# A change to a kernel

A Trainium2 kernel in Tile. Each change is traced through the code before it is run; then its result is given, and at the end why.

## The reference

~~~python
import jax, jax.numpy as jnp
from jax import lax
import numpy as np
D_MODEL = 1024
BATCH = 1
SEQ = 512
DEPTH = 1
HEAD_DIM = 64
MOBA_HEADS = 8
SB_HEADS = 8
MOBA_WIDTH = MOBA_HEADS * HEAD_DIM
SB_WIDTH = SB_HEADS * HEAD_DIM
MOBA_BLOCK = 256
MOBA_TOPK = 3
MOBA_QCHUNK = 64
SB_QBLOCK = 128
ROPE_THETA = 10000.0
D_FF = 2816
CONV_WIDTH = 3
N_BRANCHES = 2
RMS_EPS = 1e-6
NEG = -1e30
IN_SIZES = (MOBA_WIDTH, MOBA_WIDTH, MOBA_WIDTH, SB_WIDTH, SB_WIDTH, SB_WIDTH, N_BRANCHES * D_MODEL)
IN_COLS = sum(IN_SIZES)
IN_SPLITS = tuple(int(s) for s in np.cumsum(IN_SIZES)[:-1])
kernel_name = "hybrid_moba_stickbreaking_convglu"
def rms_norm(x, g):
    xf = x.astype(jnp.float32)
    y = xf * lax.rsqrt(jnp.mean(xf * xf, axis=-1, keepdims=True) + RMS_EPS)
    return (y * g.astype(jnp.float32)).astype(x.dtype)
def to_heads(t, n_heads):
    b, s, _ = t.shape
    return t.reshape(b, s, n_heads, HEAD_DIM).transpose(0, 2, 1, 3)
def from_heads(t):
    b, h, s, d = t.shape
    return t.transpose(0, 2, 1, 3).reshape(b, s, h * d)
def rope(t, pos):
    half = HEAD_DIM // 2
    inv = ROPE_THETA ** (-jnp.arange(half, dtype=jnp.float32) / half)
    ang = pos[:, None] * inv[None, :]
    cos, sin = jnp.cos(ang), jnp.sin(ang)
    tf = t.astype(jnp.float32)
    t1, t2 = tf[..., :half], tf[..., half:]
    out = jnp.concatenate([t1 * cos - t2 * sin, t2 * cos + t1 * sin], axis=-1)
    return out.astype(t.dtype)
def moba_attention(q, k, v):
    b, h, s, d = q.shape
    nb = -(-s // MOBA_BLOCK)
    pad = nb * MOBA_BLOCK - s
    kp = jnp.pad(k, ((0, 0), (0, 0), (0, pad), (0, 0)))
    vp = jnp.pad(v, ((0, 0), (0, 0), (0, pad), (0, 0)))
    k_blk = kp.reshape(b, h, nb, MOBA_BLOCK, d)
    v_blk = vp.reshape(b, h, nb, MOBA_BLOCK, d)
    k_mean = jnp.mean(k_blk.astype(jnp.float32), axis=3)
    gate = jnp.einsum('bhtd,bhnd->bhtn', q.astype(jnp.float32), k_mean)
    q_block = jnp.arange(s) // MOBA_BLOCK
    past = jnp.arange(nb)[None, :] < q_block[:, None]
    gate = jnp.where(past, gate, NEG)
    n_sel = min(MOBA_TOPK, nb)
    _, idx = lax.top_k(gate, n_sel)
    nc = s // MOBA_QCHUNK
    q_c = q.reshape(b, h, nc, MOBA_QCHUNK, d).transpose(2, 0, 1, 3, 4)
    idx_c = idx.reshape(b, h, nc, MOBA_QCHUNK, n_sel).transpose(2, 0, 1, 3, 4)
    scale = HEAD_DIM ** -0.5
    gather = jax.vmap(jax.vmap(lambda blocks, ids: blocks[ids]))
    def chunk(args):
        c, qc, ic = args
        blk = (c * MOBA_QCHUNK) // MOBA_BLOCK
        t = c * MOBA_QCHUNK + jnp.arange(MOBA_QCHUNK)
        k_own = lax.dynamic_index_in_dim(k_blk, blk, axis=2, keepdims=False)
        v_own = lax.dynamic_index_in_dim(v_blk, blk, axis=2, keepdims=False)
        s_own = jnp.einsum('bhqd,bhkd->bhqk', qc, k_own, preferred_element_type=jnp.float32) * scale
        kpos = blk * MOBA_BLOCK + jnp.arange(MOBA_BLOCK)
        s_own = jnp.where(kpos[None, :] <= t[:, None], s_own, NEG)
        k_sel = gather(k_blk, ic)
        v_sel = gather(v_blk, ic)
        s_sel = jnp.einsum('bhqd,bhqnkd->bhqnk', qc, k_sel, preferred_element_type=jnp.float32) * scale
        valid = jnp.arange(n_sel) < blk
        s_sel = jnp.where(valid[:, None], s_sel, NEG)
        logits = jnp.concatenate([s_own, s_sel.reshape(b, h, MOBA_QCHUNK, n_sel * MOBA_BLOCK)], axis=-1)
        p = jax.nn.softmax(logits, axis=-1)
        p_own = p[..., :MOBA_BLOCK].astype(v.dtype)
        p_sel = p[..., MOBA_BLOCK:].reshape(b, h, MOBA_QCHUNK, n_sel, MOBA_BLOCK).astype(v.dtype)
        return (jnp.einsum('bhqk,bhkd->bhqd', p_own, v_own)
                + jnp.einsum('bhqnk,bhqnkd->bhqd', p_sel, v_sel))
    out = lax.map(chunk, (jnp.arange(nc), q_c, idx_c))
    return out.transpose(1, 2, 0, 3, 4).reshape(b, h, s, d)
def stick_breaking_attention(q, k, v):
    b, h, s, d = q.shape
    nc = s // SB_QBLOCK
    q_c = q.reshape(b, h, nc, SB_QBLOCK, d).transpose(2, 0, 1, 3, 4)
    spos = jnp.arange(s)
    scale = HEAD_DIM ** -0.5
    def block(args):
        c, qc = args
        t = c * SB_QBLOCK + jnp.arange(SB_QBLOCK)
        z = jnp.einsum('bhqd,bhkd->bhqk', qc, k, preferred_element_type=jnp.float32) * scale
        causal = spos[None, :] < t[:, None]
        log_1m = jnp.where(causal, -jax.nn.softplus(z), 0.0)
        after = lax.cumsum(log_1m, axis=3, reverse=True) - log_1m
        a = jnp.where(causal, jnp.exp(jax.nn.log_sigmoid(z) + after), 0.0)
        return jnp.einsum('bhqk,bhkd->bhqd', a.astype(v.dtype), v)
    out = lax.map(block, (jnp.arange(nc), q_c))
    return out.transpose(1, 2, 0, 3, 4).reshape(b, h, s, d)
def causal_depthwise_conv(u, w, bias):
    s = u.shape[1]
    up = jnp.pad(u, ((0, 0), (CONV_WIDTH - 1, 0), (0, 0)))
    out = up[:, 0:s] * w[0]
    for i in range(1, CONV_WIDTH):
        out = out + up[:, i:i + s] * w[i]
    return out + bias
def setup_inputs(seed: int = 0) -> dict:
    key = jax.random.key(seed)
    ks = jax.random.split(key, 14)
    f32 = jnp.float32
    nrm = lambda k, shape, fan: jax.random.normal(k, shape, f32) * (fan ** -0.5)
    return {
        "x": jax.random.normal(ks[0], (BATCH, SEQ, D_MODEL), f32),
        "g_mix": 1.0 + 0.01 * jax.random.normal(ks[1], (DEPTH, D_MODEL), f32),
        "w_in": nrm(ks[2], (DEPTH, D_MODEL, IN_COLS), D_MODEL),
        "b_gate": 0.01 * jax.random.normal(ks[3], (DEPTH, N_BRANCHES * D_MODEL), f32),
        "w_branch_a": nrm(ks[4], (DEPTH, MOBA_WIDTH, D_MODEL), MOBA_WIDTH),
        "w_branch_b": nrm(ks[5], (DEPTH, SB_WIDTH, D_MODEL), SB_WIDTH),
        "w_out": nrm(ks[6], (DEPTH, D_MODEL, D_MODEL), D_MODEL),
        "g_ffn": 1.0 + 0.01 * jax.random.normal(ks[7], (DEPTH, D_MODEL), f32),
        "w_up": nrm(ks[8], (DEPTH, D_MODEL, 2 * D_FF), D_MODEL),
        "conv_w": nrm(ks[9], (DEPTH, CONV_WIDTH, 2 * D_FF), CONV_WIDTH),
        "conv_b": 0.01 * jax.random.normal(ks[10], (DEPTH, 2 * D_FF), f32),
        "w_down": nrm(ks[11], (DEPTH, D_FF, D_MODEL), D_FF),
        "g_final": 1.0 + 0.01 * jax.random.normal(ks[12], (D_MODEL,), f32),
    }
def reference(x, g_mix, w_in, b_gate, w_branch_a, w_branch_b, w_out, g_ffn, w_up, conv_w, conv_b, w_down, g_final):
    b, s, _ = x.shape
    pos = jnp.arange(s, dtype=jnp.float32)
    for layer in range(DEPTH):
        h = rms_norm(x, g_mix[layer])
        proj = h @ w_in[layer]
        qa, ka, va, qb, kb, vb, gates = jnp.split(proj, IN_SPLITS, axis=-1)
        qa = rope(to_heads(qa, MOBA_HEADS), pos)
        ka = rope(to_heads(ka, MOBA_HEADS), pos)
        ya = from_heads(moba_attention(qa, ka, to_heads(va, MOBA_HEADS)))
        yb = from_heads(stick_breaking_attention(to_heads(qb, SB_HEADS), to_heads(kb, SB_HEADS),
                                                 to_heads(vb, SB_HEADS)))
        g = jax.nn.sigmoid(gates + b_gate[layer]).reshape(b, s, N_BRANCHES, D_MODEL)
        merged = g[:, :, 0] * (ya @ w_branch_a[layer]) + g[:, :, 1] * (yb @ w_branch_b[layer])
        x = x + merged @ w_out[layer]
        h = rms_norm(x, g_ffn[layer])
        u = causal_depthwise_conv(h @ w_up[layer], conv_w[layer], conv_b[layer])
        u_gate, u_val = jnp.split(u, 2, axis=-1)
        x = x + (jax.nn.silu(u_gate) * u_val) @ w_down[layer]
    return rms_norm(x, g_final)
_drawn_inputs = setup_inputs
def setup_inputs(seed=0):
    import zlib
    import numpy as np
    out = dict(_drawn_inputs(seed))
    spreads = {}
    factors = {'g_mix': 8.0, 'b_gate': 30.934, 'g_ffn': 32.687, 'conv_b': 32.635, 'g_final': 33.324}
    for name, (base, spread) in spreads.items():
        noise = np.random.default_rng([zlib.crc32(name.encode()), seed]).standard_normal(out[name].shape)
        drawn = base * np.exp(spread * noise) if base else spread * noise
        out[name] = __import__('jax').numpy.asarray(drawn.astype(out[name].dtype))
    for name, factor in factors.items():
        out[name] = (out[name] * factor).astype(out[name].dtype)
    return out
~~~

## The kernel

This version passes the check below. Parts that the changes do not touch are left out, as marked.

~~~python
from contextlib import ExitStack
import numpy as np
import concourse.bass as bass
import concourse.tile as tile
from concourse import mybir
from concourse._compat import with_exitstack
from concourse.masks import make_identity
F32 = mybir.dt.float32
F32R = mybir.dt.float32r
BF = mybir.dt.bfloat16
AF = mybir.ActivationFunctionType
OP = mybir.AluOpType
AX = mybir.AxisListType
PSUM = bass.MemoryType.PSUM
S = 512
D = 1024
KT = D // 128
QT = S // 128
FF = 2816
FT = FF // 128
EPS = 1e-6
# ... lines 22 to 35 stand in the diff
def trunk_layer(ctx: ExitStack, tc: tile.TileContext, x: bass.AP, xT: bass.AP, w: bass.AP, vec: bass.AP,
                gfin: bass.AP, trig: bass.AP, out: bass.AP):
    nc = tc.nc
    def pool(stack, name, bufs, space=None, side=None):
        kw = {}
        if space is not None:
            kw["space"] = space
        if side is not None:
            kw["side"] = side
        return stack.enter_context(tc.tile_pool(name=name, bufs=bufs, reuse_waits="tile", **kw))
    ctx.enter_context(tc.manual_schedule(engines={mybir.EngineType.PE}))
    consts = pool(ctx, "consts", 1)
    wraw = pool(ctx, "wraw", 5)
    wsp = pool(ctx, "wsp", 3)
    def wload(key, pieces=1, eng=None):
        raw = wraw.tile([128, 1024], F32, name="raw")
        hi = wsp.tile([128, 1024], F32R, name="whi")
        lo = wsp.tile([128, 1024], F32R, name="wlo")
        n = 1024 // pieces
        for i in range(pieces):
            sl = slice(i * n, (i + 1) * n)
            (eng if eng is not None and i == 0 else nc.sync).dma_start(raw[:, sl], w[WIDX[key]][:, sl])
            if eng is not None and i == 0:
                nc.scalar.preload_act_table_set("sqrt_and_others")
        for i in range(pieces):
            sl = slice(i * n, (i + 1) * n)
            nc.scalar.activation(hi[:, sl], raw[:, sl], AF.Copy)
            nc.vector.tensor_sub(lo[:, sl], raw[:, sl], hi[:, sl].bitcast(F32))
        return hi, lo
# ... lines 65 to 146 left out
    for k in range(KT):
# ... lines 148 to 169 left out
        for n, (i, j) in enumerate(((0, 0), (0, 1), (1, 0))):
            if k == KT - 1 and n == 2:
                r1 = rstd_cols(ssq, pmm, "mm", "n1")
# ... lines 173 to 187 left out
    bcast_rows(r1, pmm, "mm", rb)
    def vproj_a():
        vps.extend(pmm.tile([128, S], F32, name="mm") for _ in range(2))
        vproj_steps((0, 1), (2, 3), wva)
        vproj_steps(range(2, KT), range(QT))
        ps = vps
        for t in range(QT):
            if t % 2:
                nc.scalar.activation(va[:, t], ps[t], AF.Copy, scale=r1[:, t:t + 1])
# ... lines 197 to 217 stand in the diff
                for i in group:
                    nc.gpsimd.dma_start(usum[i], flat(("ui", i, 0), 2), max_dma_last_dim=8192)
                for i in group:
                    adds(usum[i][0:2], flat(("ui", i, 2), 1))
                for i in group:
                    adds(usum[i][3], usum[i][0])
                for i in group:
                    adds(usum[i][2], usum[i][3])
        sums_of(MIXED)
# ... lines 227 to 236 left out
    def proj(key, use):
        wt = wload(key)
# ... lines 239 to 245 left out
    def vproj_b(g):
        wt = tuple(wload(("vb", g, h)) for h in range(2))
        for t in range(QT):
# ... lines 249 to 256 left out
            if t % 2:
                dst = vb[:, t - 1:t + 1, g * 256:(g + 1) * 256]
# ... lines 259 to 267 left out
    def split_out(hl, o):
        act = nc.scalar.activation(hl[:, 0], o, AF.Copy)
        return act, nc.vector.tensor_sub(hl[:, 1], o, hl[:, 0].bitcast(F32))
# ... lines 271 to 312 left out
    def scores(br, pairs, seg):
        scs = [psc.tile([128, 2, 512], F32, name="sc") for _ in pairs]
        if br == "a":
# ... lines 316 to 321 left out
            for qt, o, n in seg:
                for i in range(2):
                    for m, (c, d) in enumerate(((0, 0), (0, 1), (1, 0))):
                        for h in range(4):
                            r0 = h * 32
# ... lines 327 to 331 left out
        for p, sc in zip(pairs, scs):
            for qt, o, n in seg:
                for m, (c, d) in enumerate(((0, 0), (0, 1), (1, 0))):
                    for h in range(2):
                        q, k, r0 = stk[br, p][h]
# ... lines 337 to 355 left out
    def weights_b(sc, seg):
# ... lines 357 to 366 left out
        for j, (qt, o, n) in enumerate(seg):
            r0 = o + j
# ... lines 369 to 435 left out
    def gates(i):
        pend[i] = []
        def use(b, ps):
# ... lines 439 to 441 left out
            pend[i].append(g)
# ... lines 443 to 456 left out
    gsig = pool(ysta, "gsig", 6, side="right")
    attend("b", (0, 1), GAPS_B)
    attend("b", (2, 3), GAPS_B)
    fill(1000)
# ... lines 461 to 485 stand in the diff
    oxa = [oxp.tile([128, 2, 4, 256], F32R, name=f"oa{j}") for j in range(HP)]
    oxb = [oxp.tile([128, 3, 256], F32, name=f"ob{j}") for j in range(HP)]
    x1d = pool(ctx, "x1d", 1, bass.MemoryType.DRAM)
    x1D = [x1d.tile([128, D], F32, name=f"x1D{t}") for t in range(QT)]
    tst = ExitStack()
    mtp = pool(tst, "mtp", 1)
    psp = pool(tst, "psp", 1)
    ulo = {i: wdr.tile([128, 2, 512], F32R, name=f"ulo{i}") for i in AHEAD}
    ahead = list(AHEAD)
    def both(q):
        return q.rearrange("h p c -> p h c")
    def split_ahead():
# ... lines 498 to 509 stand in the diff
            fillers.append(gates(i))
            fill(1000)
        wab = wload(("ab", i))
        g = pend[i]
        for b, br in enumerate("ab"):
            ps = pmm.tile([128, S], F32, name="mm")
            for p in range(4):
                mm3(ps, blk(wab, b * 4 + p), (yhl[br, p][:, 0], yhl[br, p][:, 1]), p == 0, p == 3)
            nc.vector.tensor_mul(g[b], g[b], ps)
# ... lines 519 to 529 stand in the diff
    psB = ExitStack()
    po = pool(psB, "po", 1, PSUM)
    def bank(n):
        return po.tile([128, 512], F32, name=f"b{n}")
    oq = {n: [bank(2 * i + t) for t in range(2)] for i, n in enumerate(("c22", "c12", "c21", "c11"))}
# ... lines 535 to 538 left out
    ocb = pool(ost, "ocb", 1, side="right")
    osp = pool(ost, "osp", 4, side="right")
    t2 = [ocb.tile([128, 512], F32, name=f"ot{j}") for j in range(HP)]
# ... lines 542 to 546 left out
    def rload(key):
        raw = wraw.tile([128, 1024], F32, name="raw")
        nc.sync.dma_start(raw, w[WIDX[key]])
        return raw
    splits = []
    def split_in(p, raw):
        lo = p.tile([128, 1024], F32R, name="wlo")
        hi = p.tile([128, 1024], F32R, name="whi")
        splits.append((nc.scalar.activation(hi, raw, AF.Copy), nc.vector.tensor_sub(lo, raw, hi.bitcast(F32))))
        return hi, lo
# ... lines 557 to 560 left out
    def first_pass(cq, j, n, xa, keys, t2, pools, last):
        if t2 is None:
            r1, r2 = (wraw.tile([128, 1024], F32, name="raw") for _ in range(2))
            nc.sync.dma_start(r2.rearrange("p (h c) -> p h c", h=2), keys[0][0:2].rearrange("h p c -> p h c"))
            nc.sync.dma_start(r1[:, :512], w[WIDX[keys[1]]][:, :512])
            nc.sync.dma_start(r1[:, 512:], keys[0][2])
        else:
# ... lines 568 to 575 stand in the diff
        steps = [("c22", 1, w2, 0), ("c21", 3, w2, 1), ("c11", 0, w1, 0), ("c12", 2, w1, 1)]
        if j == n - 1 and last:
            steps = steps[2:] + steps[1::-1]
# ... lines 579 to 593 stand in the diff
            with tc.issue_after(add.ins) if add else ExitStack():
                add = nc.vector.tensor_add(cq["c21"][t], cq["c21"][t], cq["u2", t])
            u3 = cq["u3", t] = p.tile([128, 512], F32, name=f"p1s{t}")
            lact = nc.scalar.activation(u3, cq["c21"][t], AF.Copy)
        for t in range(2):
            with tc.issue_after(add.ins):
                last = nc.vector.tensor_add(cq["c12"][t], cq["c22"][t], cq["u2", t])
        return last, lact
    slots = ((wsp, wsp), (wsp, osp), (osp, osp), (osp, wsp))
    for j in range(HP):
        first_pass(oq, j, HP, oxa[j], (osum[j], ("out", 2 * j)), None, slots[j], True)
    def oprep(j, p):
        ra = rload(("out", 2 * j + 1))
        nc.sync.dma_start(t2[j], osum[j][3])
        xs = xsp.tile([128, 2, 3, 256], F32R, name="xs")
        split_out(xs.rearrange("p a b c -> p a (b c)"), oxb[j].rearrange("p b c -> p (b c)"))
        return xs, split_in(p, ra)
    def oprep4(j):
        w4 = xsp.tile([128, 2, 512], F32R, name="w4", bufs=2)
        return (w4[:, 0], w4[:, 1]), split_out(w4, t2[j])
    second = []
    for j in range(3):
# ... lines 616 to 622 stand in the diff
        sl = slice(h * 512, (h + 1) * 512)
        op = nc.vector.tensor_sub if h else nc.vector.tensor_add
        ins = op(x1[:, t, sl], x1[:, t, sl], oq[f"c{t // 2 + 1}{h + 1}"][t % 2])
        nc.sync.dma_start(x1D[t][:, sl], x1[:, t, sl])
        return ins
    x1n = [oxp.tile([128, 2, D], F32, name=f"oa{T}") for T in range(2)]
    turn_banks = {(1, 0): oq["c21"], (1, 1): oq["c22"], (0, 0): oq["c22"], (0, 1): oq["c12"]}
# ... lines 630 to 632 left out
    def inline(*steps):
        for f in steps:
            n = len(nc.cur_bb.bb.instructions)
            with ExitStack() as st:
                for i in tail.values():
# ... lines 638 to 642 left out
    def x1_scale(T):
# ... lines 644 to 646 left out
        nc.vector.tensor_scalar(v, v, 1.0 / D, EPS, op0=OP.mult, op1=OP.add)
        r = rsqrt(v, *rest)
        for h in range(2):
            sl = slice(h * 512, (h + 1) * 512)
            for t in range(2):
                o, i, c = x1n[T][:, t, sl], x1[:, 2 * T + t, sl], r[:, t:t + 1]
                if t:
                    nc.scalar.activation(o, i, AF.Copy, scale=c)
# ... lines 655 to 663 left out
    def x1_out(T, h, order=(0, 2, 1, 3)):
# ... lines 665 to 673 left out
    def upload_hi(p):
        raw = rload(("up",) + upq.pop(0))
        wup.append((p.tile([128, 1024], F32R, name="whi"), p.tile([128, 1024], F32R, name="wlo"), raw))
        nc.scalar.activation(wup[-1][0], raw, AF.Copy)
    def upload_lo(n):
        hi, lo, raw = wup[n]
        nc.vector.tensor_sub(lo, raw, hi.bitcast(F32))
    for j in range(HP):
        if j < 2:
            with tc.issue_after(last.ins), tc.issue_after(lact.ins):
# ... lines 684 to 686 left out
                lact, last = w4s[-1][1]
        (xs, wa), (w4, _) = second[j], w4s[j]
# ... lines 689 to 698 left out
        for j, (xs, wa) in enumerate(second):
# ... lines 700 to 712 left out
    def up_half(ps, wt, T):
        sl = slice(T * 256, (T + 1) * 256)
        for n, k in enumerate((0, 2, 1, 3, 4, 6, 5, 7)):
            mm3(ps[:, sl], blk(wt, k), (h2[k][:, 0, sl], h2[k][:, 1, sl]), n == 0, n == KT - 1, skip_group_check=True)
    def up_mm():
        wt = wload(("up",) + upq.pop(0))
        ps = up_ps()
        for n, k in enumerate((0, 2, 1, 3, 4, 6, 5, 7)):
            mm3(ps, blk(wt, k), (h2[k][:, 0], h2[k][:, 1]), n == 0, n == KT - 1)
        return ps
    ups = [up_ps() for _ in range(4)]
# ... lines 724 to 733 left out
    gp = pool(ctx, "gp", 1)
    xb = [gp.tile([128, 3, 256], F32, name=f"xb{j}") for j in range(8)]
    tmp = [gp.tile([128, 3, 256], F32, name=f"xb{j}") for j in range(8, NP)]
    t2 = [gp.tile([128, 512], F32, name=f"t2{j}") for j in range(2)]
    ast = ExitStack()
# ... lines 739 to 747 stand in the diff
        uc = []
        for b, u in enumerate(us):
            c = b * FT + i
            t = up.tile([128, S], F32, name=f"t{b}")
            nc.scalar.activation(t, u, AF.Identity, bias=cb[:, c:c + 1], scale=cw[:, 2, c:c + 1])
            nc.vector.scalar_tensor_tensor(t[:, 1:], u[:, :S - 1], cw[:, 1, c:c + 1], t[:, 1:],
                                           op0=OP.mult, op1=OP.add)
            nc.vector.scalar_tensor_tensor(t[:, 2:], u[:, :S - 2], cw[:, 0, c:c + 1], t[:, 2:],
                                           op0=OP.mult, op1=OP.add)
            uc.append(t)
        nc.scalar.activation(uc[0], uc[0], AF.Silu)
# ... lines 759 to 772 stand in the diff
        return h32[h][:, :, T * 256:(T + 1) * 256]
    def mixes():
        neg = cw[:, :, FT + MIXED[0]:FT + MIXED[-1] + 1]
        nc.vector.tensor_scalar(neg, neg, -1.0, None, op0=OP.mult)
        b11, b12, b21, b22 = (quad(h, T) for h in range(2) for T in range(2))
        nc.vector.tensor_sub(b11, b11, b12)
        nc.vector.tensor_sub(b12, b22, b12)
        nc.vector.scalar_tensor_tensor(b22, b11, -1.0, b22, op0=OP.mult, op1=OP.subtract)
        nc.vector.scalar_tensor_tensor(b21, b22, -1.0, b21, op0=OP.mult, op1=OP.subtract)
        for n, q in enumerate((b11, b22, b12, b21)):
            nc.scalar.activation(tm4[n][:, 0], q, AF.Copy)
# ... lines 784 to 791 left out
    def wmix(i, parts, n=1024, lo=None):
        raw = wraw.tile([128, 1024], F32, name="raw")
        hi = wsp.tile([128, 1024], F32R, name="whi")
        wlo = wsp.tile([128, 1024], F32R, name="wlo")
        for sl, src in parts:
            nc.sync.dma_start(raw[:, sl] if isinstance(sl, slice) else raw.rearrange("p (h c) -> p h c", h=2), src)
        if lo is not None:
            for h in (1, 0):
                nc.sync.dma_start(wlo[:, h * 512:(h + 1) * 512].bitcast(F32), lo[:, h].bitcast(F32))
        nc.scalar.activation(hi[:, :n], raw[:, :n], AF.Copy)
        if lo is None:
            nc.vector.tensor_sub(wlo[:, :n], raw[:, :n], hi[:, :n].bitcast(F32))
        return hi, wlo
    def first_four(i):
        wa = wmix(i, [(slice(0, 1024), w[WIDX["up", i, 0]])])
# ... lines 807 to 809 left out
        quarter(X, wa, 0, rows_of(0, 0), True)
        quarter(Q, wa, 1, rows_of(1, 0), False)
        quarter(Y, wb, 1, mixed_rows(1), True)
        quarter(Z, wb, 0, mixed_rows(3), False)
        p1s, p5s, v = (tmp[i % 2][:, n] for n in range(3))
        nc.scalar.activation(p1s, X, AF.Copy)
        nc.scalar.activation(p5s, Y, AF.Copy)
        nc.vector.tensor_add(v, Z, p5s)
        return ps1, ps2, p1s, v
    def last_three(i, ps1, ps2, p1s, v):
        X, Q, Y, Z = ps1[:, :256], ps1[:, 256:], ps2[:, :256], ps2[:, 256:]
        wc = wmix(i, [(None, both(usum[i][2:4]))], lo=ulo.get(i))
        wd = wmix(i, [(slice(0, 512), w[WIDX["up", i, 1]][:, 512:])], 512)
        quarter(X, wc, 1, mixed_rows(2), False)
        quarter(Y, wc, 0, rows_of(1, 1), False)
        quarter(Z, wd, 0, mixed_rows(4), False)
        u2 = tmp[2][:, i % 2]
        nc.scalar.activation(u2, X, AF.Copy)
        u = up.tile([128, 2, S], F32, name="u", bufs=1)
        nc.vector.tensor_add(u[:, 0, :256], Q, p1s)
# ... lines 830 to 842 stand in the diff
        plain(i)
    prev = None
    for i in MIXED:
        cur = i, *first_four(i)
# ... lines 847 to 855 stand in the diff
    pd = pool(dst, "pd", 1, PSUM)
    cq = {n: [pd.tile([128, 512], F32, name=f"{n}{t}") for t in range(2)] for n in ("c11", "c21", "c12", "c22")}
    acc = {(t, h): cq[f"c{t // 2 + 1}{h + 1}"][t % 2] for t in range(QT) for h in range(2)}
    t2p = pool(ctx, "t2p", 1, side="right")
    t2 += [t2p.tile([128, 512], F32, name=f"t2{j}") for j in range(2, NP)]
    dsp = [pool(ctx, "dsp0", 2, side="right")]
    nsplit = [0]
    def place():
        n = nsplit[0]
# ... lines 865 to 876 stand in the diff
    x1q = pool(ctx, "x1q", 1)
    x1R = x1q.tile([128, QT, D], F32, name="x1R")
    fin = pool(ctx, "fin", 1)
    on = fin.tile([128, QT, D], F32, name="on")
# ... lines 881 to 904 stand in the diff
                with tc.issue_after(last.ins):
                    last = nc.vector.tensor_add(cq["c22"][t], cq["c22"][t], cq["u3", t])
        if j < NP - NL:
            prod(cq["c11"], xs, 0, wa, 0, False, False, skip_group_check=True)
            prod(cq["c21"], xs, 2, w4, 0, False, False, skip_group_check=True)
            prod(cq["c12"], xs, 1, wa, 1, False, False, skip_group_check=True)
        else:
            held.append((xs, wa, w4))
        if j < QT:
            nc.sync.dma_start(x1R[:, j], x1D[j])
        if j == 2:
            with tc.issue_after(lact.ins):
                nc.scalar.activation(junk[:, :1], padt[:, :1], AF.Sqrt)
        if j == QT:
            nc.sync.dma_start(gb, gfin[None, :].to_broadcast([128, D]))
            for t in (2, 3):
                with tc.issue_after(last.ins):
                    last = residual(t, 1)
    for t in range(2):
        for h in range(2):
# ... lines 925 to 931 stand in the diff
        end = t == 1
        with tc.issue_after(scaled[-1].ins) if end and n else ExitStack():
            nc.scalar.activation(junk, acc[t, h], AF.Square, accum_out=fs[:, n:n + 1])
        if n == 0 or end:
            mul = nc.vector.tensor_mul(on[:, t, sl], acc[t, h], gb[:, sl])
        if n == 0:
            nc.vector.tensor_scalar(fs[:, 2:3], fs[:, 0:1], 1.0 / D, EPS, op0=OP.mult, op1=OP.add)
# ... lines 939 to 941 left out
        with tc.issue_after(mul.ins) if end else ExitStack():
            nc.vector.scalar_tensor_tensor(v, fs[:, 1:2], 1.0 / D, fs[:, 2:3], op0=OP.mult, op1=OP.add)
        nc.vector.reciprocal(r, s)
        nc.vector.scalar_tensor_tensor(s, r, r, v, op0=OP.mult, op1=OP.mult)
        nc.vector.scalar_tensor_tensor(r, s, -3.0, r, op0=OP.add, op1=OP.mult)
        rows = out[0, t * 128:(t + 1) * 128]
        if end:
            nc.vector.tensor_scalar(on[:, t, 384:], on[:, t, 384:], r, None, op0=OP.mult)
            nc.sync.dma_start(rows[:, 384:], on[:, t, 384:])
            nc.scalar.activation(on[:, t, :384], on[:, t, :384], AF.Copy, scale=r)
            nc.scalar.dma_start(rows[:, :384], on[:, t, :384])
            return
        for g in (1 - h, h):
            o = on[:, t, g * 512:(g + 1) * 512]
            if g == h:
                nc.vector.scalar_tensor_tensor(o, acc[t, g], r, gb[:, sl], op0=OP.mult, op1=OP.mult)
            else:
                scaled.append(nc.scalar.activation(o, o, AF.Copy, scale=r))
            nc.sync.dma_start(rows[:, g * 512:(g + 1) * 512], o)
    fss = [consts.tile([128, 6], F32, name=f"fs{t}") for t in range(QT)]
    for n, (xs, wa, w4) in enumerate(held):
# ... lines 963 to 967 left out
    for t in (0, 1):
        for h in range(2):
            for n, (xs, wa, w4) in enumerate(held):
                mm3(acc[t, h], tuple(xs[:, c, h, t * 128:(t + 1) * 128] for c in range(2)), blk(wa, h, 512),
                    False, n == NL - 1, skip_group_check=True)
            ending(t, h, h, fss[t])
    dst.close()
def pack(w_in, w_a, w_b, w_out, w_up, w_down):
    def rows(m, c):
        return m[:, c].reshape(m.shape[0] // 128, 128, len(c)).transpose(1, 0, 2).reshape(128, -1)
    c128 = np.arange(128)
# ... lines 979 to 981 left out
    first = np.concatenate([halves(base, 0, i) for base in (0, 512) for i in range(2)])
    for k in range(4):
        t["qk0", k] = rows(w_in[k * 256:(k + 1) * 256], first)
    for n, base in enumerate((0, 512)):
        for i in range(2):
            t["mqk", n, i] = rows(w_in, halves(base, 1, i))
    for j in range(4):
        t["va", j] = rows(w_in[j * 256:(j + 1) * 256], 1024 + np.arange(512))
    for g in range(2):
        for h in range(2):
            t["vb", g, h] = rows(w_in[h * 512:(h + 1) * 512], 2560 + g * 256 + np.arange(256))
    for p in range(4):
        for n, base in enumerate((1536, 2048)):
            t["sqk", p, n] = rows(w_in, base + p * 128 + c128)
    for i in range(KT):
        for b in range(2):
# ... lines 998 to 1007 stand in the diff
        t["down", i] = w_down[i * 128:(i + 1) * 128]
    for i in MIXED:
        d = {(a, b): t["up", i, a][:, b * 512:(b + 1) * 512] for a in range(2) for b in range(2)}
        for j, pair in enumerate(((d[0, 0], d[1, 0]), (d[0, 1], d[1, 1]), (d[1, 0], d[1, 1]))):
            t["ui", i, j] = np.stack(pair).reshape(128, 1024)
    for j in range(NP):
        t["dx", j] = np.concatenate([w_down[(2 * j + b) * 128:(2 * j + b + 1) * 128, 512:] for b in range(2)], axis=1)
    return np.ascontiguousarray(np.stack([t[k] for k in WORDER]))
def kernel(**inputs):
    import concourse.bacc as bacc
    from concourse.bass_utils import run_bass_kernel_spmd
    a = {k: np.asarray(v) for k, v in inputs.items()}
    w = pack(a["w_in"][0], a["w_branch_a"][0], a["w_branch_b"][0], a["w_out"][0], a["w_up"][0], a["w_down"][0])
    xT = np.ascontiguousarray(np.concatenate([a["x"][0].T, a["g_mix"][0][:, None]], axis=1)).reshape(KT, 128, S + 1)
    def colv(v):
        return v.reshape(-1, 128).T
    vec = np.ascontiguousarray(np.concatenate(
        [colv(a["g_ffn"][0]), colv(a["b_gate"][0])]
        + [colv(a["conv_w"][0, i]) for i in range(3)] + [colv(a["conv_b"][0])], axis=1))
    inv = (10000.0 ** (-np.arange(32, dtype=np.float32) / np.float32(32))).astype(np.float32)
    ang = np.tile(inv, 4)[:, None] * np.arange(S, dtype=np.float32)[None, :]
    trig = np.ascontiguousarray(np.stack([np.cos(ang), np.sin(ang)], axis=1).astype(np.float32))
    arrays = {"x": np.ascontiguousarray(a["x"][0]), "xT": xT, "w": w, "vec": vec, "gfin": np.ascontiguousarray(a["g_final"]), "trig": trig}
    nc = bacc.Bacc("TRN2", target_bir_lowering=False, num_devices=1, dynamic_dma_scratch_size=1024)
    args = [nc.dram_tensor(n, v.shape, mybir.dt.from_np(v.dtype), kind="ExternalInput").ap() for n, v in arrays.items()]
# ... lines 1033 to 1037 left out
~~~

## The check

Each version is built for the chip and then run in the instruction-level simulator with its race detector on. The run must end, and the outputs must be finite and agree with the reference within bounds. A version can fail by a data race, a semaphore race, a deadlock, NaN or inf, wrong values, a read of memory that it has not written, or a refusal by the build. The simulator fills memory that was never written with NaN and refuses most reads of bytes that still belong to an earlier tile. Tile gives a tile its slot at its first write; tiles of one tag take their slots in the order in which the code first writes them, while other ready work may be reordered; a deadlock over slots is found when the kernel is built. The race detector takes semaphore waits and drains, with what follows from them, as order. Queue order serves between TensorE's matmuls and transposes, except in the row-tile case below; on another engine it does not order a compute instruction's write after an earlier compute instruction's read, whatever the distance. It also counts as data races, when nothing orders them, two engines on one PSUM bank and 32-partition quadrant, reads included; two matmuls from different row tiles of one tiling mode into one bank and quadrant; and two Pool instructions in which different Q7 cores both read or both write the same 16 partitions, the cores being counted from each operand's start partition. A wait on an engine's compute instruction covers its earlier compute instructions. Most reads of SBUF or PSUM bytes last written under another tensor's name are refused, padding included.

## Change 1, to the kernel above

~~~diff
--- before.py
+++ after.py
@@ -22,14 +22,17 @@
 NG = 3
 NWARM = 9 * (448,) + (128,)
 NP = FT // 2
-MIXED = range(4, 16)
+MIXED = range(4, 22)
+SPILL = (1, 2, 3, 4)
+DSUM = (0, 5, 6)
 AHEAD = MIXED
 NL = 3
 WORDER = ([(n, k) for n in ("qk0", "va") for k in range(4)] + [("vb", g, h) for g in range(2) for h in range(2)]
           + [("mqk", n, i) for n in range(2) for i in range(2)] + [("sqk", p, n) for p in range(4) for n in range(2)]
           + [("g", i, b) for i in range(KT) for b in range(2)] + [("ab", i) for i in range(KT)]
           + [("out", k) for k in range(KT)] + [("oi", j, i) for j in range(KT // 2) for i in range(3)] + [("up", i, b) for i in range(FT) for b in range(2)]
-          + [("ui", i, j) for i in MIXED for j in range(3)] + [("down", k) for k in range(FT)] + [("dx", j) for j in range(NP)])
+          + [("ui", i, j) for i in MIXED for j in range(3)] + [("down", k) for k in range(FT)] + [("dx", j) for j in range(NP)]
+          + [("di", j, i) for j in DSUM for i in range(3)])
 WIDX = {k: i for i, k in enumerate(WORDER)}
 NEG = -1e30
 @with_exitstack
@@ -197,21 +200,24 @@
             else:
                 nc.vector.tensor_scalar(va[:, t], ps[t], r1[:, t:t + 1], None, op0=OP.mult)
     wdr = pool(ctx, "wdr", 1, bass.MemoryType.DRAM)
+    dsum = {j: wdr.tile([4, 128, 512], F32, name=f"dsum{j}") for j in DSUM}
     def flat(key, n):
         return w[WIDX[key]:WIDX[key] + n].rearrange("i p (h c) -> (i p h c)", h=2).rearrange("(n p c) -> n p c", p=128, c=512)
     def adds(out, in_):
         nc.gpsimd.dma_start(out, in_, accum_op=OP.add, max_dma_last_dim=8192)
+    def quarter_sums(key, qs):
+        for j, q in qs.items():
+            nc.gpsimd.dma_start(q, flat((key, j, 0), 2), max_dma_last_dim=8192)
+        for j, q in qs.items():
+            adds(q[0:2], flat((key, j, 2), 1))
+        for q in qs.values():
+            adds(q[2], q[1])
+        for q in qs.values():
+            adds(q[3], q[2])
     osum = [wdr.tile([4, 128, 512], F32, name=f"osum{j}") for j in range(KT // 2)]
     small = consts.tile([128, 32], F32, name="small")
     with tc.issue_after(nc.gpsimd.tensor_copy(small[:, 31:], r1[:, :1]).ins):
-        for j, q in enumerate(osum):
-            nc.gpsimd.dma_start(q, flat(("oi", j, 0), 2), max_dma_last_dim=8192)
-        for j, q in enumerate(osum):
-            adds(q[0:2], flat(("oi", j, 2), 1))
-        for q in osum:
-            adds(q[2], q[1])
-        for q in osum:
-            adds(q[3], q[2])
+        quarter_sums("oi", dict(enumerate(osum)))
         usum = {i: wdr.tile([4, 128, 512], F32, name=f"usum{i}") for i in MIXED}
         def sums_of(pairs, n=3):
             for group in (pairs[j:j + n] for j in range(0, len(pairs), n)):
@@ -461,25 +467,19 @@
     psA.close()
     psB = ExitStack()
     spare = pool(psB, "spare", 1, PSUM)
-    spare.tile([128, 2, 512], F32, name="spare")
+    phi = spare.tile([128, 2, 512], F32R, name="spare")
     pmm = pool(psB, "pmm2", 6, PSUM)
     asta.close()
     HP = KT // 2
-    def a_side(odd, put, tm, xa, xb, minus=False):
+    def a_side(odd, put, tm, xa, xb):
         if not odd:
             put(tm[:, 0::4])
             return
         put(xb[:, 0::2])
-        if minus:
-            nc.vector.tensor_sub(tm[:, 1], xb[:, 2], tm[:, 4])
-            nc.vector.tensor_sub(tm[:, 3], tm[:, 0], tm[:, 4])
-            nc.vector.tensor_add(tm[:, 2], tm[:, 1], tm[:, 0])
-            nc.vector.tensor_sub(xb[:, 1], tm[:, 2], xb[:, 0])
-            return lambda: split_out(xa.rearrange("p a b c -> p a (b c)"), tm[:, :4].rearrange("p b c -> p (b c)"))
-        nc.vector.tensor_add(tm[:, 1], tm[:, 4], xb[:, 2])
+        nc.vector.tensor_sub(tm[:, 1], xb[:, 2], tm[:, 4])
         nc.vector.tensor_sub(tm[:, 3], tm[:, 0], tm[:, 4])
-        nc.vector.tensor_sub(tm[:, 2], tm[:, 1], tm[:, 0])
-        nc.vector.tensor_sub(xb[:, 1], xb[:, 0], tm[:, 2])
+        nc.vector.tensor_add(tm[:, 2], tm[:, 1], tm[:, 0])
+        nc.vector.tensor_sub(xb[:, 1], tm[:, 2], xb[:, 0])
         return lambda: split_out(xa.rearrange("p a b c -> p a (b c)"), tm[:, :4].rearrange("p b c -> p (b c)"))
     mst = ExitStack()
     oxp = pool(mst, "oxp", 1)
@@ -498,12 +498,11 @@
         if not ahead:
             return
         i = ahead.pop(0)
-        raw = psp.tile([128, 2, 512], F32, name="praw", bufs=2)
+        raw = psp.tile([128, 2, 512], F32, name="praw", bufs=3)
         nc.gpsimd.dma_start(raw, both(usum[i][2:4]))
-        hi = psp.tile([128, 2, 512], F32R, name="phi")
-        nc.scalar.activation(hi, raw, AF.Copy)
+        nc.scalar.activation(phi, raw, AF.Copy)
         lo = raw.bitcast(F32R)
-        nc.vector.tensor_sub(lo, raw, hi.bitcast(F32))
+        nc.vector.tensor_sub(lo, raw, phi.bitcast(F32))
         nc.gpsimd.dma_start(ulo[i], lo)
     for i in range(KT):
         if i >= NG:
@@ -519,11 +518,11 @@
         if i % 2 == 0:
             tm = mtp.tile([128, 5, 256], F32, name="tm")
         g0, g1 = (u.rearrange("p (t c) -> p t c", t=2) for u in g)
-        split = a_side(i % 2, lambda dst: nc.vector.tensor_add(dst, g0, g1), tm, oxa[i // 2], oxb[i // 2], True)
+        split = a_side(i % 2, lambda dst: nc.vector.tensor_add(dst, g0, g1), tm, oxa[i // 2], oxb[i // 2])
         if split:
             turned_in = split()
-        split_ahead()
-        split_ahead()
+        for _ in range(2 + i % 2):
+            split_ahead()
     tst.close()
     ysta.close()
     psB.close()
@@ -568,8 +567,8 @@
             r0 = rload(keys[0])
             r1 = rload(keys[1])
             r2 = wraw.tile([128, 1024], F32, name="raw")
-            nc.vector.tensor_sub(r2, r0, r1)
-            nc.vector.tensor_sub(r1[:, 512:], r0[:, 512:], r2[:, :512])
+            nc.vector.tensor_add(r2, r0, r1)
+            nc.vector.tensor_add(r1[:, 512:], r1[:, :512], r2[:, 512:])
             nc.scalar.activation(t2, r1[:, 512:], AF.Copy)
         w2 = split_in(pools[0], r2)
         w1 = split_in(pools[1], r1)
@@ -579,15 +578,12 @@
         for m, b, wt, h in steps:
             prod(cq[m], xa, b, wt, h, j == 0, j == n - 1)
         return splits[-1]
-    def sums(cq, p, minus=False):
+    def sums(cq, p):
         for t in range(2):
             p1s = p.tile([128, 512], F32, name=f"p1s{t}")
             nc.scalar.activation(p1s, cq["c11"][t], AF.Copy)
             u2 = p.tile([128, 512], F32, name=f"u2{t}")
-            if minus:
-                nc.vector.tensor_sub(u2, p1s, cq["c12"][t])
-            else:
-                nc.vector.tensor_add(u2, cq["c12"][t], p1s)
+            nc.vector.tensor_sub(u2, p1s, cq["c12"][t])
             cq["u2", t] = u2
         add = None
         for t in range(2):
@@ -616,7 +612,7 @@
         with tc.issue_after(turned_in[1].ins) if j == 2 else ExitStack():
             second.append(oprep(j, (wsp, osp, osp)[j]))
     w4s = [oprep4(j) for j in range(2)]
-    last, lact = sums(oq, ocb, True)
+    last, lact = sums(oq, ocb)
     sums2 = xsp.tile([128, 2, QT], F32, name="sums2", bufs=1)
     sqj = ocb.tile([128, 512], F32, name="ot0")
     def x1_add(t, h):
@@ -739,9 +735,11 @@
     xap = pool(ast, "xap", 1)
     def xtile(j):
         return xap.tile([128, 2, 4, 256], F32R, name=f"xa{j}")
-    xa = [xtile(j) for j in range(5)]
+    xa = {j: xtile(j) for j in range(5)}
+    away = {}
     h32 = [xap.tile([128, 4, S], F32, name=f"xa{5 + h}") for h in range(2)]
     tm4 = [xtile(j) for j in range(7, NP)]
+    adr = pool(ctx, "adr", 1, bass.MemoryType.DRAM)
     ust = ExitStack()
     up = pool(ust, "up", 2)
     def glu(i, us):
@@ -759,14 +757,30 @@
         ua, ub = (u.rearrange("p (t c) -> p t c", t=2) for u in uc)
         if i % 2 == 0:
             glu.tm = up.tile([128, 5, 256], F32, name="tm", bufs=1)
-        elif i // 2 == len(xa):
-            xa.append(xtile(i // 2))
-        if i // 2 == len(xb):
-            xb.append(gp.tile([128, 3, 256], F32, name=f"xb{i // 2}"))
-        split = a_side(i % 2, lambda dst: nc.vector.tensor_mul(dst, ua, ub), glu.tm, xa[i // 2] if i % 2 else None, xb[i // 2])
+            j = i // 2
+            if j >= len(xb):
+                xb.append(gp.tile([128, 3, 256], F32, name=f"xb{SPILL[j - 8]}"))
+        elif i // 2 not in xa:
+            j = i // 2
+            xa[j] = xtile(j if j < 7 else SPILL[j - 7])
+        j = i // 2
+        split = a_side(i % 2, lambda dst: nc.vector.tensor_mul(dst, ua, ub), glu.tm, xa[j] if i % 2 else None, xb[j])
         if split and i < FT - 1:
             split()
+            if j in SPILL:
+                away["a", j] = adr.tile([128, 2, 4, 256], F32R, name=f"da{j}")
+                nc.gpsimd.dma_start(away["a", j], xa[j])
+                if j != SPILL[-1]:
+                    away["b", j] = adr.tile([128, 3, 256], F32, name=f"db{j}")
+                    nc.gpsimd.dma_start(away["b", j], xb[j])
         return split
+    def home():
+        for n, j in enumerate(SPILL):
+            xa[j] = xtile(7 + n)
+            nc.gpsimd.dma_start(xa[j], away["a", j])
+            if j != SPILL[-1]:
+                xb[j] = gp.tile([128, 3, 256], F32, name=f"xb{8 + n}")
+                nc.gpsimd.dma_start(xb[j], away["b", j])
     def plain(i):
         return glu(i, [ups.pop(0) if ups else up_mm() for _ in range(2)])
     def quad(h, T):
@@ -830,13 +844,14 @@
         nc.vector.tensor_add(u[:, 1, 256:], X, v)
         nc.vector.tensor_add(u.rearrange("p b s -> p (b s)")[:, 256:768].rearrange("p (n c) -> p n c", n=2),
                              ps2.rearrange("p (n c) -> p n c", n=2), u2[:, None].to_broadcast([128, 2, 256]))
-        glu(i, (u[:, 0], u[:, 1]))
+        return glu(i, (u[:, 0], u[:, 1]))
     for i in range(2):
         plain(i)
     for k in range(KT):
         nc.gpsimd.dma_start(h32[k // 4][:, k % 4], h2[k][:, 0].bitcast(F32))
     for k in range(KT):
         nc.gpsimd.dma_start(h32[k // 4][:, k % 4], h2[k][:, 1].bitcast(F32), accum_op=OP.add)
+    quarter_sums("di", dsum)
     for i in range(2, MIXED[0]):
         if i == MIXED[0] - 1:
             mixes()
@@ -847,9 +862,8 @@
         if prev:
             last_three(*prev)
         prev = cur
-    last_three(*prev)
-    for i in range(MIXED[-1] + 1, FT):
-        split = plain(i)
+    split = last_three(*prev)
+    home()
     psB.close()
     hst.close()
     dst = ExitStack()
@@ -865,12 +879,17 @@
         nsplit[0] += 1
         c = "wwwaaww"[n] if n < 7 else "bbwaaww"[n % 7]
         return wsp if c == "w" else dsp[c == "b"]
-    for j in range(NP):
-        if j == 3:
+    order = [j for j in range(NP) if j not in SPILL] + list(SPILL)
+    for n, j in enumerate(order):
+        if n == 3:
             split()
             ust.close()
             dsp.append(pool(ctx, "dsp1", 2, side="right"))
-        first_pass(cq, j, NP, xa[j], (("dx", j), ("down", 2 * j)), t2[j], (place(), place()), True)
+        made = j in DSUM
+        first_pass(cq, n, NP, xa[j], (dsum[j] if made else ("dx", j), ("down", 2 * j)), None if made else t2[n],
+                   (place(), place()), True)
+        if made:
+            nc.sync.dma_start(t2[n], dsum[j][3])
     ast.close()
     xsp = pool(ctx, "xsp", 3)
     cmb = pool(ctx, "cmb", 1)
@@ -881,24 +900,27 @@
     gb = fin.tile([128, D], F32, name="gb")
     junk = fin.tile([128, 512], F32, name="junk")
     filled = []
-    def prep(j, ra):
-        nc.vector.tensor_sub(t2[j], ra[:, :512], t2[j])
+    def prep(n):
+        j = order[n]
+        ra = rload(("down", 2 * j + 1))
+        if j not in DSUM:
+            nc.vector.tensor_add(t2[n], ra[:, :512], t2[n])
         wa = split_in(place(), ra)
         xs = xsp.tile([128, 2, 3, 256], F32R, name="xs")
         w4 = xsp.tile([128, 2, 512], F32R, name="w4")
         filled.append(split_out(xs.rearrange("p a b c -> p a (b c)"), xb[j].rearrange("p b c -> p (b c)"))[1])
-        return xs, wa, (w4[:, 0], w4[:, 1]), split_out(w4, t2[j])
-    ready = [prep(j, rload(("down", 2 * j + 1))) for j in range(2)]
+        return xs, wa, (w4[:, 0], w4[:, 1]), split_out(w4, t2[n])
+    ready = [prep(n) for n in range(2)]
     last, lact = sums(cq, cmb)
     held = []
     def residual(t, h):
-        return nc.vector.tensor_add(acc[t, h], acc[t, h], x1R[:, t, h * 512:(h + 1) * 512])
+        op = nc.vector.tensor_sub if h else nc.vector.tensor_add
+        return op(acc[t, h], acc[t, h], x1R[:, t, h * 512:(h + 1) * 512])
     for j in range(NP):
         xs, wa, w4, _ = ready.pop(0)
         if j + 2 < NP:
-            ra = rload(("down", 2 * j + 5))
             with tc.issue_after(last.ins), tc.issue_after(lact.ins):
-                ready.append(prep(j + 2, ra))
+                ready.append(prep(j + 2))
                 lact, last = ready[-1][3]
         if j == 1:
             for t in range(2):
@@ -925,7 +947,8 @@
             with tc.issue_after(last.ins), tc.issue_after(filled[-1].ins):
                 last = residual(t, h)
     with tc.issue_after(last.ins):
-        nc.vector.tensor_scalar(gb, gb, -0.5, None, op0=OP.mult)
+        nc.vector.tensor_scalar(gb[:, :512], gb[:, :512], -0.5, None, op0=OP.mult)
+        nc.vector.tensor_scalar(gb[:, 512:], gb[:, 512:], 0.5, None, op0=OP.mult)
     scaled = []
     def ending(t, n, h, fs):
         sl = slice(h * 512, (h + 1) * 512)
@@ -998,10 +1021,14 @@
             t["g", i, b] = rows(w_in, 3072 + b * 1024 + i * 128 + c128)
         t["ab", i] = np.concatenate([rows(w_a, i * 128 + c128), rows(w_b, i * 128 + c128)], axis=1)
         t["out", i] = w_out[i * 128:(i + 1) * 128]
+    def quarters(key, m, j):
+        q = {(a, b): m[(2 * j + a) * 128:(2 * j + a + 1) * 128, b * 512:(b + 1) * 512] for a in range(2) for b in range(2)}
+        for i, pair in enumerate(((q[0, 0], q[0, 1]), (q[0, 0], q[1, 0]), (q[0, 1], q[1, 1]))):
+            t[key, j, i] = np.stack(pair).reshape(128, 1024)
     for j in range(KT // 2):
-        q = {(a, b): w_out[(2 * j + a) * 128:(2 * j + a + 1) * 128, b * 512:(b + 1) * 512] for a in range(2) for b in range(2)}
-        for i, pair in enumerate(((q[0, 0], q[0, 1]), (q[0, 0], q[1, 0]), (q[0, 1], q[1, 1]))):
-            t["oi", j, i] = np.stack(pair).reshape(128, 1024)
+        quarters("oi", w_out, j)
+    for j in DSUM:
+        quarters("di", w_down, j)
     for i in range(FT):
         for b in range(2):
             t["up", i, b] = rows(w_up, b * FF + i * 128 + c128)
~~~

### Trace

**Step 1. Hunks in order.**
- Constants: MIXED becomes 4..21 (18 entries, AHEAD too); SPILL=(1,2,3,4), DSUM=(0,5,6); "di" rows join WORDER.
- DRAM: `dsum` tiles in `wdr`; `quarter_sums` replaces the inline osum sums.
- PSUM: `spare` becomes `phi`, F32R, 2 banks, written by ScalarE and read by VectorE.
- `a_side` and `sums` keep only the minus form; `first_pass` adds instead of subtracting.
- `split_ahead`: 3 `praw` slots, no SBUF `phi`, 2 or 3 calls per i.
- FFN: `xa` becomes a dict; spill to `adr` DRAM; `home()` restores; late xa/xb tiles take tags xa1..xa4 and xb1..xb3.
- Down projection: `order`, `dsum` loads, `prep(n)`, residual sign, `gb` signs.
- Host `pack`: `quarters`.

**Step 2. Sum tables.** `flat((key, j, 0), 2)` reads rows 0 and 1 of "di", contiguous by `for j in DSUM for i in range(3)`. The tile starts as [q00, q01, q00, q10]. Adding row 2 (q01, q11) to q[0:2] gives q00+q01 and q01+q11; then q[2]=q00+q01+q11, and q[3] is the sum of all four. In `first_pass` with t2 None, r2=[q00+q01, q01+q11] and r1=[q00, q00+q01+q11]. The arithmetic path has r0=("dx",j)=[q01,q11] and r1=("down",2j)=[q00,q01]. `tensor_add(r2, r0, r1)` gives the same r2, and `tensor_add(r1[:, 512:], r1[:, :512], r2[:, 512:])` gives q00+q01+q11. `prep` adds q10 for j not in DSUM; a DSUM entry loads `dsum[j][3]`. Both paths agree.

**Step 3. Are the signs right after the subtracting form is dropped?** Let A11=tm0, A21=tm4, A12=xb0, A22=xb2. Then tm1=A22−A21, tm3=A11−A21, tm2=A22−A21+A11, xb1=tm2−A12.
- Products: c22=tm1(B11+B12), c21=tm3(B12+B22), c11=A11B11, c12=tm2(B11+B12+B22); u2=c11−c12.
- c11+A12B21 is C11.
- c21+u2+A22(ΣB): the A11 terms cancel and A21B11+A22B21 remains, which is C21.
- c22+u2+xb1·B22 has A11 coefficient −B12 and A12 coefficient −B22: it is −C12.
- c22+u3 has A21 coefficient −B12 and A22 coefficient −B22: it is −C22.

The h=1 halves are thus negated. `op = nc.vector.tensor_sub if h` gives −C−x. `gb[:, 512:]` takes +0.5 where the other half takes −0.5, which restores the sign, and Square ignores it. In `ending` both uses index `gb[:, sl]` with the same half. Values hold.

**Step 4. `phi` in PSUM.** [128,2,512] of 4 bytes is 2 banks; pmm2 has 6, total 8. ScalarE writes a 4-byte dtype, which the Trainium skill's PSUM page allows. `tensor_sub(lo, raw, phi.bitcast(F32))` has one PSUM input, within that page's limit of one for VectorE. One tile serves all 18 entries: activation k+1 overwrites what subtraction k read. The same tile is named both times, so Tile records the dependency and emits the wait across engines. PE writes only the other six banks until `psB.close()`, whose reuse waits on phi's accessors. Can that wait form a cycle? The last subtraction needs a `praw` load, hence `usum`, produced by Pool-queue DMAs that need no later matmul. No cycle appears.

**Step 5. `split_ahead` counts.** Four even i give 8 calls and four odd give 12: 20 calls for 18 entries, the surplus returning at `if not ahead`. Every ulo[4..21] is written before `wmix` reads it. Space: 3×4096 B equals the old 2×4096+4096.

**Step 6. Spill by hand.**
- i=3, j=1: split() writes all of xa[1], `xb[:, 0::2]` and `xb[:, 1]` fill xb[1], then both go to da1 and db1. j=2,3 likewise at i=5,7; j=4 at i=9 spills xa only.
- i=11: xa[5]=xtile(5), the h32 tag, as in the earlier code. i=13: xa[6].
- i=15, j=7: xtile(SPILL[0]) is tag xa1, whose old tile was last read by the da1 DMA; the slot release waits for it. j=8,9,10 take xa2, xa3, xa4.
- i=16, j=8: len(xb)=8, so the tile is named xb1; i=18 gives xb2, i=20 gives xb3. First writes come at i=17,19,21, after the spills of 3,5,7.
- `home()`: xa[1..4] go to tags xa7..xa10, held by tm4 until the last mixed step; xb[1..3] go to tags xb8..xb10, held by tmp. xb[4] never moved.

Does any read take bytes under an old name? The dict and list entries are replaced, so `first_pass` and `prep` see the restored tiles.

F32R copies are issued from gpsimd on both legs. The DMA page says a float32r destination casts and that casts need SWDGE; Pool satisfies it, and the data was already rounded.

**Step 7. Deferred last split.** i=21 now ends in `return glu(...)` through `last_three`, so `split` is that closure; without the added return it would be None. It runs at n==3, before j=10 is consumed at n=6 of order [0,5,6,7,8,9,10,1,2,3,4]. Its `xb[10]` part was written inside `a_side`. `ust.close()` follows it.

**Step 8. Order indices.** `first_pass(cq, n, NP, ...)` passes n, so start at 0 and stop at 10 hold. t2[0..10] is complete after the `t2p` extension. DSUM falls at n=0,1,2. `prep(n)` maps through `order`; raw loads inside `issue_after` run on sync, while the edges go only to the engines of `last` and `lact`. `wraw` use per made step falls from three to two.

**Step 9. Up-weight queue.** plain(0..3) needs 8 halves: 4 in `ups`, 4 through `up_mm`. The construction of `upq` and the number of preloads are in lines left out, so this is not decided here. `neg` spans cw columns FT+4..FT+21, inside 44.

**Step 10. Pool queue.** `quarter_sums("di", dsum)` and the spills wait on earlier producers; the `home` loads wait on tm4, tmp and the spills, all issued earlier. Accumulating DMAs of one dsum tile each read or add to bytes that an earlier one wrote (q[0:2], then q[1] into q[2], then q[2] into q[3]), so Tile orders them by semaphore, which the DMA page requires.

**Step 11. Weighing.** No printed line gives a fault. The riskiest new access is the reuse of tags xa1..xa4 and xb1..xb3 while originals are in DRAM, closed by the spill DMAs preceding the reuse and by `xa[j] = xtile(7 + n)` rebinding. The sign change is closed by the `gb` pair and `residual`. The forecast is a pass, with residual doubt on unseen queue lines and slot order.

Verdict before the run: it passes the check (chance of passing: 80 in 100).

### Result

The version passed the check.

## Why change 1 passed

A near version produced NaN or inf:

~~~text
NonfiniteError: ulo20_2624 has 65536 nan elements, 100%
~~~

From that version to this one (the hunks that bear on the fault; 12 others are left out):

~~~diff
--- before.py
+++ after.py
@@ -25,4 +25,5 @@
 MIXED = range(4, 22)
 SPILL = (1, 2, 3, 4)
+DSUM = (0, 5, 6)
 AHEAD = MIXED
 NL = 3
@@ -520,9 +519,9 @@
             tm = mtp.tile([128, 5, 256], F32, name="tm")
         g0, g1 = (u.rearrange("p (t c) -> p t c", t=2) for u in g)
-        split = a_side(i % 2, lambda dst: nc.vector.tensor_add(dst, g0, g1), tm, oxa[i // 2], oxb[i // 2], True)
+        split = a_side(i % 2, lambda dst: nc.vector.tensor_add(dst, g0, g1), tm, oxa[i // 2], oxb[i // 2])
         if split:
             turned_in = split()
-        split_ahead()
-        split_ahead()
+        for _ in range(2 + i % 2):
+            split_ahead()
     tst.close()
     ysta.close()
~~~

The easiest place to break is the count of `split_ahead()` calls. `MIXED = range(4, 22)` has 18 entries, and `AHEAD = MIXED` makes every one of them a `ulo` tile. `last_three` reads each one through `lo=ulo.get(i)`, and `wmix` then loads it into `wlo` with no subtraction to fill it. Only `nc.gpsimd.dma_start(ulo[i], lo)` in `split_ahead` writes these tiles, one entry per call.

The near version kept two calls per trip. Over the 8 trips of `for i in range(KT)` that is 16 calls, which pop entries 4 to 19, so `ulo[20]` and `ulo[21]` were never written. Its message names `ulo20_2624` as 100% nan: the task's rule that unwritten memory holds NaN, met at the first unwritten entry to be read. `ulo21` would come next (not run).

Here `for _ in range(2 + i % 2):` gives 4 × 2 + 4 × 3 = 20 calls. All 18 entries are written, and the last two calls return at `if not ahead`. The kernel before the change had 12 entries for 16 calls, a margin that the longer `MIXED` used up. The deciding rule comes from the code and the message.

On a chip. No chip run of this version is shown, and a pass in the simulator leaves that open.

The trace in hindsight. The forecast was right. Step 5 decided it: 20 calls for 18 entries, which is exactly the count the near version lacked at 16. Step 11 named the reuse of tags xa1 to xa4 and xb1 to xb3 as the riskiest access, while the run beside it broke in the `ulo` count; that reuse also held. Step 9 left `upq` open because its lines are left out, and the pass settles it for the simulator, along with the slot order doubted in step 11. The sign algebra of step 3 recounts correctly.

To carry over. When a range that sizes a set of tiles is lengthened, count the calls that fill them one per call, over all loop trips, against the number of tiles later read.
